# A change to a kernel

A Trainium2 kernel in Tile. Each change is traced through the code before it is run; then its result is given, and at the end why.

## The inputs

From the reference program:

~~~python
D_MODEL = 1024
BATCH = 1
SEQ = 256
DEPTH = 2
GRID_W = 64
CTX_LEN = 256
MIX_WIDTH = D_MODEL
GLA_WIDTH = MIX_WIDTH // 2
GLA_HEADS = 4
GLA_DV = GLA_WIDTH // GLA_HEADS
GLA_DK = GLA_DV // 2
GLA_KDIM = GLA_HEADS * GLA_DK
GLA_GATE_RANK = 16
GLA_GATE_NORM = 16.0
GLA_CHUNK = 64
NA_WIDTH = MIX_WIDTH - GLA_WIDTH
NA_HEADS = 8
NA_DH = NA_WIDTH // NA_HEADS
NA_WIN_H = 8
NA_WIN_W = 16
ROPE_BASE = 10000.0
D_FF = 11 * D_MODEL // 4
N_EXPERTS = 8
TOP_K = 2
D_FF_EXPERT = 7 * D_MODEL // 2
N_DENSE = (DEPTH + 1) // 2
N_MOE = DEPTH // 2
EPS = 1e-6
PROJ_SIZES = (GLA_KDIM, GLA_KDIM, GLA_WIDTH, GLA_WIDTH, 2 * GLA_GATE_RANK, NA_WIDTH, NA_WIDTH, NA_WIDTH)
PROJ_TOTAL = 2 * GLA_KDIM + 2 * GLA_WIDTH + 2 * GLA_GATE_RANK + 3 * NA_WIDTH
kernel_name = "hybrid_gla_natten_moe_dit"
_drawn_inputs = setup_inputs
def setup_inputs(seed: int = 0) -> dict:
    key = jax.random.key(seed)
    ks = jax.random.split(key, 24)
    nrm = lambda k, shape, scale: jax.random.normal(k, shape, jnp.float32) * scale
    D = D_MODEL
    return {
        "x": nrm(ks[0], (BATCH, SEQ, D), 1.0),
        "c": nrm(ks[1], (BATCH, D), 1.0),
        "ctx": nrm(ks[2], (BATCH, CTX_LEN, D), 1.0),
        "c_ctx": nrm(ks[3], (D,), 1.0),
        "w_ada": nrm(ks[4], (DEPTH, D, 6 * D), 0.5 * D ** -0.5),
        "b_ada": nrm(ks[5], (DEPTH, 6 * D), 0.02),
        "g_pre_mix": 1.0 + nrm(ks[6], (DEPTH, D), 0.02),
        "g_post_mix": 1.0 + nrm(ks[7], (DEPTH, D), 0.02),
        "g_pre_ffn": 1.0 + nrm(ks[8], (DEPTH, D), 0.02),
        "g_post_ffn": 1.0 + nrm(ks[9], (DEPTH, D), 0.02),
        "w_in": nrm(ks[10], (DEPTH, D, PROJ_TOTAL), D ** -0.5),
        "gla_w_gate": nrm(ks[11], (DEPTH, 2, GLA_GATE_RANK, GLA_KDIM), GLA_GATE_RANK ** -0.5),
        "gla_b_gate": nrm(ks[12], (DEPTH, 2, GLA_KDIM), 0.1),
        "gla_g_norm": 1.0 + nrm(ks[13], (DEPTH, GLA_DV), 0.02),
        "na_rpb": nrm(ks[14], (DEPTH, NA_HEADS, 2 * NA_WIN_H - 1, 2 * NA_WIN_W - 1), 0.1),
        "w_out": nrm(ks[15], (DEPTH, MIX_WIDTH, D), MIX_WIDTH ** -0.5),
        "ffn_w_gate": nrm(ks[16], (N_DENSE, D, D_FF), D ** -0.5),
        "ffn_w_up": nrm(ks[17], (N_DENSE, D, D_FF), D ** -0.5),
        "ffn_w_down": nrm(ks[18], (N_DENSE, D_FF, D), D_FF ** -0.5),
        "moe_w_router": nrm(ks[19], (N_MOE, D, N_EXPERTS), D ** -0.5),
        "moe_w_gate": nrm(ks[20], (N_MOE, N_EXPERTS, D, D_FF_EXPERT), D ** -0.5),
        "moe_w_up": nrm(ks[21], (N_MOE, N_EXPERTS, D, D_FF_EXPERT), D ** -0.5),
        "moe_w_down": nrm(ks[22], (N_MOE, N_EXPERTS, D_FF_EXPERT, D), D_FF_EXPERT ** -0.5),
    }
def setup_inputs(seed=0):
    import zlib
    import numpy as np
    out = dict(_drawn_inputs(seed))
    spreads = {}
    factors = {'g_post_mix': 2.848, 'na_rpb': 8.0, 'g_pre_ffn': 2.944, 'g_post_ffn': 8.0}
    for name, (base, spread) in spreads.items():
        noise = np.random.default_rng([zlib.crc32(name.encode()), seed]).standard_normal(out[name].shape)
        drawn = base * np.exp(spread * noise) if base else spread * noise
        out[name] = __import__('jax').numpy.asarray(drawn.astype(out[name].dtype))
    for name, factor in factors.items():
        out[name] = (out[name] * factor).astype(out[name].dtype)
    return out
~~~

## The kernel

This version passes the check below. Parts that the changes do not touch are left out, as marked.

~~~python
from contextlib import ExitStack
import numpy as np
import concourse.bass as bass
import concourse.tile as tile
from concourse import mybir
from concourse._compat import with_exitstack
F32 = mybir.dt.float32
F32R = mybir.dt.float32r
I32 = mybir.dt.int32
AF = mybir.ActivationFunctionType
ALU = mybir.AluOpType
AX = mybir.AxisListType
P = 128
D = 1024
KD = D // P
NT = 512
# ... lines 17 to 19 left out
NE = 8
# ... lines 21 to 26 left out
def make_consts():
    i = np.arange(P)
    s, c = i[:, None], i[None, :]
    same = (s // 64) == (c // 64)
    groups = {}
    def put(group, name, a):
        g = groups.setdefault(group, ([], {}))
        at = sum(x.shape[1] for x in g[0])
        a = np.asarray(a, np.float32)
        g[1][name] = (at, a.shape[1])
        g[0].append(a)
    put("base", "ident", np.eye(P))
# ... lines 39 to 41 left out
    put("base", "sel", sel)
    put("base", "one", np.ones((P, 1)))
    put("base", "eps", np.full((P, 1), EPS))
# ... lines 45 to 47 left out
            rot[d + 16, d] = -1.0
        else:
            rot[d - 16, d] = 1.0
    put("mix", "rot", rot)
    t = np.arange(256)
    row, col = (t // 64).astype(np.float32), (t % 64).astype(np.float32)
    inv = np.float32(10000.0) ** (-np.arange(16, dtype=np.float32) / np.float32(16))
    cos, sin = np.zeros((P, 256)), np.zeros((P, 256))
    for d in range(P):
        ang = (row if d % 64 < 32 else col) * inv[d % 16]
        cos[d], sin[d] = np.cos(ang), np.sin(ang)
    put("mix", "cos", cos)
    put("mix", "sin", sin)
    for nm, le, ref in (("F", s <= c, 32), ("B", s >= c, 31)):
        r = (c // 64) * 64 + ref
# ... lines 63 to 68 stand in the diff
    put("moe", "want", np.repeat(np.array([RANKS]), P, 0))
    return {k: (np.ascontiguousarray(np.concatenate(g[0], 1)), g[1]) for k, g in groups.items()}
CONSTS = make_consts()
AHEAD = 3
RANK_UNIT, GATHER_UNIT, ROOM_UNIT, IDS_UNIT = 3, 24, 72, 76
WHOLE_GATHER = 12
RING = 6
@with_exitstack
def kernel_body(ctx: ExitStack, tc: tile.TileContext, A: dict, out: bass.AP):
    nc = tc.nc
    NRAW, NSPL = 5, 3
    def sbuf(**kw):
        return tc.tile_pool(reuse_waits="tile", **kw)
    pers = ctx.enter_context(sbuf(name="pers", bufs=1))
    wp = ctx.enter_context(sbuf(name="wp", bufs=1))
# ... lines 84 to 93 left out
    def banks_of(wide, halves=False):
        class Scope:
            def __enter__(self):
# ... lines 97 to 99 left out
                n = self.held.enter_context(sbuf(name="ps", bufs=8 - 2 * wide, space=space)) if wide < 4 else None
                bank_pool.append((w, n))
            def __exit__(self, *a):
                bank_pool.pop()
                return self.held.__exit__(*a)
        return Scope()
    def ps():
        w, n = bank_pool[-1]
        if n is None:
            return w.tile([P, 1024], F32, tag="psw", name="psw")[:, 0:512]
        return n.tile([P, 512], F32, tag="ps", name="ps")
# ... lines 111 to 114 left out
    def load_consts(pool, group, later=False):
        arr, where = CONSTS[group]
        t = pool.tile([P, arr.shape[1]], F32, name="cst_" + group)
# ... lines 118 to 121 left out
        def get(name, lo=0, n=None):
            o, w = where[name]
            return t[:, o + lo:o + (w if n is None else lo + n)]
        return (get, load) if later else get
# ... lines 126 to 135 left out
    class Stream:
# ... lines 137 to 140 left out
        def load(self, n):
            for k in range(len(self.raw), min(n, len(self.jobs))):
                src, a = self.jobs[k][0]
                self.raw[k] = wraw(src() if callable(src) else src, a, *self.ring[0])
                self.ring.append(self.ring.pop(0))
# ... lines 146 to 154 left out
        def gen(self):
            for k, (_, fn) in enumerate(self.jobs):
                self.prime(k + 1 + self.ahead)
                yield from fn(*self.ready[k])
        def run(self):
            for _ in self.gen():
# ... lines 161 to 167 left out
    def weave(main, filler, each):
        due = 0.0
        for i, _ in enumerate(main):
# ... lines 171 to 174 left out
        for _ in filler:
# ... lines 176 to 181 left out
    def few(gen, n):
        for _ in range(n):
# ... lines 184 to 187 left out
    def rstd_of(pool, ss, n, inv):
# ... lines 189 to 191 left out
        nc.scalar.activation(y, ss, AF.Ln, scale=inv, bias=eps_col)
        nc.scalar.activation(y, y, AF.Exp, scale=-0.5)
        nc.vector.tensor_scalar(out=v, in0=ss, scalar1=-0.5 * inv, scalar2=-0.5 * EPS, op0=ALU.mult, op1=ALU.add)
# ... lines 195 to 199 left out
        nc.vector.scalar_tensor_tensor(out=y, in0=t, scalar=1.5, in1=y, op0=ALU.add, op1=ALU.mult)
# ... lines 201 to 219 left out
    nc.vector.tensor_copy(selbc, B_("sel").unsqueeze(2).to_broadcast([P, 2, P]))
    class Halves:
        def __init__(self, name):
            self.tags = [f"{name}{i}" for i in range(2)]
            self.tiles = [pers.tile([P, KD // 2, NT], F32R, tag=t, name=t) for t in self.tags]
        def __getitem__(self, at):
# ... lines 226 to 229 left out
            return self.tiles[i][p, lo if isinstance(k, int) else slice(lo, hi), t]
        def slots(self, r):
            return self.tiles[0].rearrange("p k t -> p (k t)")[:, r * D:(r + 1) * D].rearrange("p (k s) -> p k s", k=KD)
# ... lines 233 to 245 left out
    nc.vector.tensor_scalar(out=silu, in0=silu, scalar1=1.0, scalar2=None, op0=ALU.add)
# ... lines 247 to 252 left out
    def clear_rel(pool):
        far = pool.tile([P, 6 * 64], F32, name="far")
        nc.gpsimd.memset(far, -1e30)
        for l in range(2):
            nc.gpsimd.dma_start(relD[l].rearrange("h r q x c -> (r q) h (x c)"), far.unsqueeze(1).to_broadcast([P, 8, 6 * 64]))
# ... lines 258 to 268 left out
    def ada_rows(l, j, split=False):
        acc = ps()
        w = A["w_ada"][l]
        for half in range(2):
            raws = [wraw(kview(w, 2 * half + i, slice(j * 512, (j + 1) * 512)), 2) for i in range(2)]
            yield
            for g in range(4):
                nc.tensor.matmul(acc[32 * g:32 * g + 32, :], condS[:, 4 * half + g, :],
                                 raws[g // 2][:, g % 2 * 512:(g % 2 + 1) * 512], start=half == 0, stop=half == 1)
# ... lines 278 to 286 left out
    def ada_cols(l, js):
        def finish(j, rows):
            pc = ps()
# ... lines 290 to 292 left out
            nc.vector.tensor_reduce(out=o, in_=pc.rearrange("p (a g b) -> p a b g", a=4, g=4)[:, :, 0:2, :], axis=AX.X, op=ALU.add)
            nc.vector.tensor_tensor(out=o, in0=o, in1=bcol[:, l, 4 * j:4 * j + 4].unsqueeze(2).to_broadcast([P, 4, 2]), op=ALU.add)
        late = None
        for j in js:
            rows = yield from ada_rows(l, j)
            if late is not None:
# ... lines 299 to 303 left out
    def ada_wide(pool, groups):
        for l, js, conds, done in groups:
            combos = [(j, c) for j in js for c in conds]
            tiles = [pool.tile([P, D], F32, tag="t4", name="sums") for _ in range((len(combos) + 1) // 2)]
            acc = {jc: tiles[i // 2][:, i % 2 * 512:(i % 2 + 1) * 512] for i, jc in enumerate(combos)}
            for j in js:
                for u in range(4):
                    raw = wraw(kview(A["w_ada"][l], u, slice(j * 512, (j + 1) * 512)), 2)
                    yield
                    for kk in (2 * u, 2 * u + 1):
                        for c in conds:
# ... lines 315 to 317 left out
                            else:
                                nc.vector.scalar_tensor_tensor(out=o, in0=i_, scalar=s_, in1=o, op0=ALU.mult, op1=ALU.add)
            yield
            bank = ps()
            for i, jc in enumerate(combos):
                nc.tensor.matmul(bank[32 * i:32 * i + 32, :], ones, acc[jc], start=True, stop=True)
            yield from done(l, js, conds, bank)
    def wide_cols(l, js, conds, bank):
        rows = ad.pool.tile([P, 512], F32, tag="adarows", bufs=2, name="adarows")
        nc.scalar.activation(rows, bank, AF.Copy)
        yield
        pc = ps()
# ... lines 330 to 333 left out
        i_ = pc.rearrange("p (a j x) -> p j a x", a=4, j=n)[:, :, :, 0:33:32] if len(conds) == 2 else \
            pc.rearrange("p (a j x) -> p j a x", a=4, j=n)[:, :, :, 0:1].to_broadcast([P, n, 4, 2])
        b_ = bcol[:, l, 4 * js[0]:4 * js[0] + 4 * n].rearrange("p (j a) -> p j a", j=n)
        for q in range(n):
            nc.vector.tensor_tensor(out=o[:, q], in0=i_[:, q], in1=b_[:, q].unsqueeze(2).to_broadcast([P, 4, 2]), op=ALU.add)
        yield
    gate_rows = dp.tile([2, 512], F32, name="gate_rows")
    def wide_gate(l, js, conds, bank):
        bb, gb = (ad.pool.tile([P, 512], F32, tag=t, bufs=n, name=t) for t, n in (("bb", 2), ("gb", 1)))
        for i, j in enumerate(js):
            r = slice(32 * i, 32 * i + 32)
            nc.gpsimd.dma_start(bb[r], A["b_ada"][l:l + 1, j * 512:(j + 1) * 512].to_broadcast([32, 512]))
            nc.gpsimd.dma_start(gb[r], A["g_post"][2 + l:3 + l, i * 512:(i + 1) * 512].to_broadcast([32, 512]))
        yield
        rows = ad.pool.tile([P, 512], F32, tag="adarows", bufs=2, name="adarows")
        for t, i_ in ((bb, bank), (gb, rows)):
            nc.vector.tensor_tensor(out=rows[0:64], in0=i_[0:64], in1=t[0:64], op=ALU.add if t is bb else ALU.mult)
# ... lines 351 to 353 left out
    def load_gate(gt):
        gt[0] = gtb()
        nc.gpsimd.dma_start(gt[0], gate_rows.rearrange("a b -> (a b)").unsqueeze(0).to_broadcast([P, D]))
        yield
    scales = {}
    def ada_scale(l, which, k=slice(0, KD)):
# ... lines 360 to 364 left out
        nc.vector.scalar_tensor_tensor(out=sc[:, k, :], in0=modc[l][:, base + k.start:base + k.stop, :], scalar=1.0,
                                       in1=gpre[:, 2 * which + l, k].unsqueeze(2).to_broadcast([P, n, 2]),
                                       op0=ALU.add, op1=ALU.mult)
# ... lines 368 to 370 left out
    def ada_gate(l, which, conds, gt):
        for cnd in conds:
            gt[cnd] = gtb()
        for jj in range(2):
# ... lines 375 to 378 left out
            pin(nc.gpsimd.dma_start(bb, A["b_ada"][l:l + 1, j * 512:(j + 1) * 512].to_broadcast([P, 512])))
            gb = ad.pool.tile([P, 512], F32, tag="gb", bufs=1, name="gb")
            pin(nc.gpsimd.dma_start(gb, A["g_post"][2 * which + l:2 * which + l + 1, cols].to_broadcast([P, 512])))
            rows = yield from ada_rows(l, j, True)
            yield
            for cnd in conds:
                pb = ps()
# ... lines 386 to 388 left out
                nc.vector.tensor_tensor(out=o, in0=pb, in1=bb, op=ALU.add)
                nc.gpsimd.tensor_tensor(out=o, in0=o, in1=gb, op=ALU.mult)
            yield
    def norm_x(pool, x, sink=None, junk=None):
        ss = pool.tile([P, 1], F32, tag="n_ss", bufs=2, name="n_ss")
        xn = sink if sink is not None else pool.tile([P, D], F32, tag="t4", name="xn")
        if junk is None:
            junk = pool.tile([P, D], F32, tag="t4", name="junk") if sink is x else xn
        nc.scalar.activation(junk, x, AF.Square, accum_out=ss)
        y = rstd_of(pool, ss, 1, 1.0 / D)
# ... lines 399 to 401 left out
    def norm_T(h, tt, xn, sc, sh):
        cnd = tt // 2
        tok = slice(tt * P, (tt + 1) * P)
        for d4 in range(2):
            pt = ps()
# ... lines 407 to 409 left out
            for e in range(4):
# ... lines 411 to 413 left out
                if e % 2 == 0:
                    nc.vector.tensor_scalar(out=dst, in0=src, scalar1=sc[:, d, cnd:cnd + 1],
                                            scalar2=sh[:, d, cnd:cnd + 1], op0=ALU.mult, op1=ALU.add)
                else:
                    nc.scalar.activation(dst, src, AF.Identity, scale=sc[:, d, cnd:cnd + 1], bias=sh[:, d, cnd:cnd + 1])
            o = (slice(None), slice(4 * d4, 4 * d4 + 4), tok)
# ... lines 420 to 423 left out
    def proj_T(w, c0, nb, toks, after):
        a = 8 // nb
        banks = []
        def part(u, wr, wl, lo, hi):
            if not banks:
                banks.extend(ps() for _ in range(nb))
            for b in range(nb):
# ... lines 431 to 433 left out
                for i in range(a):
                    kk = a * u + i
                    s = slice(i * nb * P + b * P, i * nb * P + (b + 1) * P)
                    mm3(banks[b][:, t], wr[:, s], wl[:, s], HR[:, kk, t], HL[:, kk, t], kk == 0, kk == KD - 1)
                yield
        srcs = [(kview(w, u, slice(c0, c0 + nb * P), a * P), a) for u in range(nb)]
        return srcs, part, lambda: after(banks)
# ... lines 441 to 466 left out
    def proj_tok_jobs(w, c0, tts, lhs, nk, after, tail=0):
        banks = {}
        nu = nk // 2
        held = {}
        def mms(u, wr, wl, tt):
            for k2 in range(2):
# ... lines 473 to 475 left out
                mm3(banks[tt], lr, ll, wr[:, s], wl[:, s], kk == 0, kk == nk - 1)
        def job(u):
            def fn(wr, wl):
                if not banks:
                    banks.update({tt: ps() for tt in tts})
# ... lines 481 to 486 left out
                if u == nu - 1:
                    for tt in tts:
# ... lines 489 to 491 left out
                        after(tt, banks[tt])
# ... lines 493 to 495 left out
    def wide_jobs(w, tts, lhs, nk, after, tail, begin=None, apart=False):
        banks, held = {}, {}
        def mms(kk, wr, wl, tt, parts):
            lr, ll = parts
            t = slice(tt * P, (tt + 1) * P)
            for a_, b_ in ((lr, wr), (lr, wl), (ll, wr)):
                for half in range(2):
                    c = slice(half * 512, (half + 1) * 512)
                    o = banks[tt][half] if apart else banks[tt][:, c]
                    nc.tensor.matmul(o, a_[:, t], b_[:, c], start=kk == 0 and b_ is wr and a_ is lr,
                                     stop=kk == nk - 1 and a_ is ll)
        def job(kk):
            def fn(wr, wl):
                if not banks:
                    banks.update({tt: (ps_half(), ps_half()) if apart else ps2() for tt in tts})
# ... lines 511 to 517 left out
                if kk == nk - 1:
# ... lines 519 to 521 left out
                    for tt in tts:
                        for v in sorted(held):
                            mms(v, held[v][0], held[v][1], tt, held[v][2])
                            if side is not None:
                                next(side, None)
                            yield
                        side = after(tt, banks[tt])
                        yield
            return fn
        return [((w[kk * P:(kk + 1) * P, :].unsqueeze(1), 1), job(kk)) for kk in range(nk)]
    def h_lhs(kk, t):
        return HR[:, kk, t], HL[:, kk, t]
    def post(pool, gt, nxt, early=None):
        def after(tt, bank):
            u = pool.tile([P, D], F32, tag="t4", name="u")
            ss = pool.tile([P, 1], F32, tag="p_ss", bufs=2, name="p_ss")
            keep = keep_order if early and tt == 1 else (lambda ins: ins)
            keep(nc.scalar.activation(u, bank, AF.Square, accum_out=ss))
            keep(nc.vector.tensor_tensor(out=u, in0=bank, in1=gt[tt // 2], op=ALU.mult))
            if early and tt == 0:
                early()
            y = rstd_of(pool, ss, 1, 1.0 / D)
            nc.vector.scalar_tensor_tensor(out=xs[tt], in0=u, scalar=y, in1=xs[tt], op0=ALU.mult, op1=ALU.add)
            return nxt(pool, tt)
        return after
    def gla_parts(l, full, qtts, nq_tok, C, W, mx, gl, nv, o_sb):
        w = A["w_in"][l]
# ... lines 549 to 570 stand in the diff
            wg4 = ge.tile([P, 512], F32, name="wg4")
            nc.sync.dma_start(wg4, A["w_gate4"][l])
            bg = ge.tile([P, 512], F32, name="bg")
            nc.sync.dma_start(bg, A["b_gate"][l:l + 1, :].to_broadcast([P, 512]))
            gn = mx.tile([P, 1], F32, name="gn")
            nc.sync.dma_start(gn, A["g_norm"][l].rearrange("(p a) -> p a", a=1))
            nc.vector.tensor_scalar(out=gn, in0=gn, scalar1=0.5, scalar2=None, op0=ALU.mult)
            st.update(wlr=wlr, wg4=wg4, bg=bg, gn=gn)
        def low_rank(ge):
            plr = ps()
            for kk in range(KD):
                g = kk % 4
                for i, h in enumerate((HR, HL)):
                    nc.tensor.matmul(plr[32 * g:32 * g + 32, :], st["wlr"][:, kk, :], h[:, kk, :].bitcast(F32),
                                     start=kk < 4 and i == 0, stop=kk >= 4 and i == 1)
# ... lines 586 to 588 left out
        def gates(ge):
            gts = []
            yield
            for tt in range(4):
                pz = ps()
                nc.tensor.matmul(pz, st["lrT"][:, tt * P:(tt + 1) * P], st["wg4"], start=True, stop=True)
                z = xs[tt][:, 512:1024] if full else gl.tile([P, 512], F32, name=f"g{tt}")
                e = ge.tile([P, 512], F32, tag="e", bufs=2, name="e")
                nc.vector.tensor_tensor(out=z, in0=pz, in1=st["bg"], op=ALU.add)
# ... lines 598 to 604 left out
        def qk_after(banks):
            st["qT"] = gl.tile([P, 2, nq_tok], F32, name="qT")
            st["kT"] = gl.tile([P, 2, NT], F32, name="kT")
            for b in range(4):
                dst, hpi = (st["qT"], b) if b < 2 else (st["kT"], b - 2)
                n = nq_tok if b < 2 else NT
                if b % 2 == 0:
                    nc.scalar.activation(dst[:, hpi, :n], banks[b][:, :n], AF.Copy, scale=0.125 if b < 2 else 1.0)
                else:
                    nc.vector.tensor_scalar(out=dst[:, hpi, :n], in0=banks[b][:, :n], scalar1=0.125 if b < 2 else 1.0,
                                            scalar2=None, op0=ALU.mult)
        def rope(ge):
            yield
            for nm in ("kT", "qT"):
                dst = st[nm]
                pr = ps()
                for hpi in range(2):
                    nc.tensor.matmul(pr[:, hpi * 256:(hpi + 1) * 256], C("rot"), dst[:, hpi, 0:256], start=True, stop=True)
                rs = ge.tile([P, 2, 256], F32, tag="rope", bufs=1, name="rope")
                nc.vector.tensor_tensor(out=rs, in0=pr.rearrange("p (a t) -> p a t", a=2),
                                        in1=C("sin").unsqueeze(1).to_broadcast([P, 2, 256]), op=ALU.mult)
                lat = dst[:, :, 0:256]
                nc.vector.tensor_tensor(out=lat, in0=lat, in1=C("cos").unsqueeze(1).to_broadcast([P, 2, 256]), op=ALU.mult)
                nc.vector.tensor_tensor(out=lat, in0=lat, in1=rs, op=ALU.add)
                yield
        def v_after(tt, bank):
            nc.scalar.activation(v[tt], bank, AF.Copy)
        def nv_after(tt, bank):
            nc.scalar.activation(nv[tt], bank, AF.Copy)
        def core(gc):
            gts, qT, kT = st["g"], st["qT"], st["kT"]
            order = ([2, 3, 0, 1], [3, 2, 1, 0])
            items = [dict(step=s_, d=d, tt=order[d][s_], out=order[d][s_] in qtts) for s_ in range(4) for d in range(2)]
            obank, seen = {}, {}
            state = [None, None]
            def s0(it):
                g = gts[it["tt"]][:, it["d"] * 256:(it["d"] + 1) * 256]
                hi, lo = it["g"] = [gc.tile([P, 256], F32R, tag=nm, bufs=2, name=nm) for nm in ("ghi", "glo")]
# ... lines 643 to 645 left out
            def s1(it):
                d, tt = it["d"], it["tt"]
                nm = "FB"[d]
                tok = slice(tt * P, (tt + 1) * P)
                g = it["g"]
                pe = ps()
                for i in range(2):
                    nc.tensor.matmul(pe[:, 0:256], W("R" + nm), g[i], start=i == 0, stop=i == 1)
                for hpi in range(2):
                    nc.tensor.transpose(pe[:, 256 + hpi * P:256 + (hpi + 1) * P], kT[:, hpi, tok], ident)
                pb = ps()
                cols, n_, typed = W("T" + nm), 256, lambda ap: ap
                if not it["out"]:
                    first = P + (63 if d == 0 else 0)
                    cols, n_, typed = cols[:, first:first + 65:64].bitcast(F32), 2, lambda ap: ap.bitcast(F32)
                for hpi in range(2):
                    for i in range(2):
                        nc.tensor.matmul(pb[:, hpi * n_:(hpi + 1) * n_], typed(g[i][:, hpi * P:(hpi + 1) * P]), cols,
# ... lines 664 to 673 stand in the diff
                    it["dec"] = lambda hpi, c: E[:, hpi, c:c + 1]
                    return
                E = gc.tile([P, 2, 256], F32, tag="E", bufs=2, name="E")
                pbv = pb.rearrange("p (a t) -> p a t", a=2)
                nc.scalar.activation(E, pbv, AF.Exp)
                En = gc.tile([P, 2, P], F32, tag="ke", bufs=2, name="ke")
                nc.scalar.activation(En, pbv[:, :, 0:P], AF.Exp, scale=-1.0)
                Es = gc.tile([P, 2, 2], F32, tag="Es", bufs=3, name="Es")
# ... lines 682 to 724 stand in the diff
                for i in range(2):
                    cs = [(it, i if it["d"] == 0 else 1 - i) for it in pair]
                    for hpi in range(2):
# ... lines 728 to 763 stand in the diff
                if i + 1 < n:
                    s0(items[i + 1])
                if 0 <= i - 2 < n and i % 2:
                    s3(items[i - 3:i - 1])
                    yield
                if i < n:
                    s1(items[i])
                    yield
                if 0 <= i - 1 < n:
                    s2(items[i - 1])
                    yield
        def r_after(pool):
            def after(tt, bank):
                r = pool.tile([P, 512], F32, tag="r", bufs=2, name="r")
                nc.scalar.activation(r, bank, AF.Tanh, scale=0.5)
                nc.vector.scalar_tensor_tensor(out=r, in0=r, scalar=1.0, in1=bank, op0=ALU.add, op1=ALU.mult)
                nc.vector.tensor_tensor(out=o_sb[tt], in0=o_sb[tt], in1=r, op=ALU.mult)
# ... lines 781 to 783 left out
    def natt(l, full, C, first, nq, nk, nv, done):
        parts, lows = {}, {}
        def prep(b):
            pool = na if b % 2 else first[0].pool
            K2 = [pool.tile([P, NT], F32R, tag=f"K2{j}", bufs=1, name=f"K2{j}") for j in range(2)]
            Q2 = [pool.tile([P, nq.shape[2]], F32R, tag=f"Q2{j}", bufs=1, name=f"Q2{j}") for j in range(2)]
            if pool not in lows:
                lows[pool] = [pool.tile([P, nq.shape[2]], F32R, name=f"ql{j}") for j in range(2)]
# ... lines 792 to 809 left out
        def n1(it):
# ... lines 811 to 814 left out
            pS = ps()
            K2, Q2, ql = parts[b]
            tok = slice(cx * 256 + qt * P, cx * 256 + (qt + 1) * P)
            nc.tensor.matmul(pS[:, :n], Q2[j][:, tok], K2[j][:, NT - n:NT], start=True, stop=False)
            nc.tensor.matmul(pS[:, :n], ql[j][:, tok], K2[j][:, NT - n:NT], start=False, stop=True)
            if cx == int(full) and j == 1 and qt == 1 and b < 2:
                prep(b + 2)
            if not cx:
                nc.vector.tensor_tensor(out=pS[:, 0:256], in0=pS[:, 0:256],
                                        in1=Bt[b][:, j, 2 - 2 * qt:6 - 2 * qt, :].rearrange("p x c -> p (x c)"), op=ALU.add)
            nm = na.tile([P, 1], F32, tag="nm", bufs=5, name="nm")
            nc.vector.tensor_reduce(out=nm, in_=pS[:, :n], axis=AX.X, op=ALU.max, negate=True)
            pr = na.tile([P, 512], F32, tag="p", bufs=4, name="p")
            rs = na.tile([P, 1], F32, tag="rs", bufs=5, name="rs")
            nc.scalar.activation(pr[:, :n], pS[:, :n], AF.Exp, bias=nm, accum_out=rs)
# ... lines 830 to 835 left out
        def n2(it):
# ... lines 837 to 841 left out
            pt = ps()
# ... lines 843 to 846 left out
        def n3(it):
# ... lines 848 to 851 left out
            pts = [PTs.pop((b, cx, jj)) for jj in range(2)]
            bank = ps()
            for i, kb in enumerate(kbs):
                for jj in range(2):
                    h = 2 * b + jj
                    nc.tensor.matmul(bank[64 * jj:64 * jj + 64, 0:256], nv[kb][:, h * 64:(h + 1) * 64], pts[jj][:, i, :],
                                     start=i == 0, stop=i == len(kbs) - 1)
            done(b, cx, bank)
# ... lines 860 to 879 left out
    def mixer(l, fill_core, fill_na, out_w, qk=None, wx=None):
# ... lines 881 to 884 left out
        if full:
            o_sb = {tt: xs[tt][:, 0:512] for tt in range(4)}
        else:
            o_sb = {tt: xs[2][:, tt * 512:(tt + 1) * 512] for tt in range(2)}
        with banks_of(0), sbuf(name="mx", bufs=1) as mx:
            C, load_mix = load_consts(mx, "mix", later=True)
            arr, where = CONSTS["gla"]
            sums = mx.tile([P, arr.shape[1]], F32R, name="sums")
            def W(name, lo=0, n=None):
                o, w_ = where[name]
                return sums[:, o + lo:o + (w_ if n is None else lo + n)]
            def load_C():
                load_mix()
                raw = wp.tile([P, 1024], F32, tag="raw", bufs=NRAW, name="raw")
                nc.sync.dma_start(raw[:, :arr.shape[1]], A["c_gla"])
                nc.vector.tensor_copy(sums, raw[:, :arr.shape[1]])
# ... lines 901 to 906 left out
            def na_done(b, cx, bank):
                t = slice(cx * 256, cx * 256 + 256)
                nc.scalar.activation(HR[:, 4 + b, t], bank[:, 0:256], AF.Copy)
                nc.vector.tensor_tensor(out=HL[:, 4 + b, t], in0=bank[:, 0:256], in1=HR[:, 4 + b, t].bitcast(F32),
# ... lines 911 to 913 left out
            with sbuf(name="gl", bufs=1) as gl:
                G = gla_parts(l, full, qtts, nq_tok, C, W, mx, gl, nv, o_sb)
# ... lines 916 to 934 left out
                def nk_after(b0):
                    def after(banks):
                        for i in range(2):
                            nc.scalar.activation(nk[:, b0 + i, :], banks[i], AF.Copy)
                    return after
                def nq_after(b0):
                    def after(banks):
                        for i in range(2):
                            nc.scalar.activation(nq[:, b0 + i, :], banks[i][:, :nq_tok], AF.Copy, scale=0.125)
# ... lines 944 to 951 left out
                with sbuf(name="gc", bufs=1) as gc:
                    weave(G["core"](gc), chain(Stream(jobs).gen(), fill_core), 1)
                    na_prep(0)
                    sr.prime(3)
            def o_turn(tt):
                pt = ps()
                for b in range(4):
                    nc.tensor.transpose(pt[:, b * P:(b + 1) * P], o_sb[tt][:, b * P:(b + 1) * P], ident)
# ... lines 960 to 977 left out
    class Out:
# ... lines 979 to 989 left out
        def run(self, after, begin=log_tables):
# ... lines 991 to 994 left out
        def places(self):
            return [self.pool.tile([P, D], F32, tag="wl", bufs=KD - NSPL, name="hs") for _ in range(2)]
    NF = FF // P
    class Dense:
        def __init__(self, *first):
# ... lines 1000 to 1002 left out
            def keep(f0):
                def after(banks):
                    res[f0] = list(banks)
                return after
            def both(f0):
                def after(banks):
                    for b in range(2):
                        hid = self.hid[f0 + b]
                        nc.scalar.activation(hid, res[f0][b], AF.Silu)
                        nc.vector.tensor_tensor(out=hid, in0=hid, in1=banks[b], op=ALU.mult)
                return after
            specs = [[(wg, f0 * P, 2, [NT] * 2, keep(f0)), (wu, f0 * P, 2, [NT] * 2, both(f0))] for f0 in range(0, NF, 2)]
            self.head = Stream(halves_jobs(specs[0], *first))
# ... lines 1016 to 1042 left out
    NFB = FFE // 512
    class Router:
        def __init__(self, mo, mg, M, sc, sh):
            self.mo, self.mg, self.M = mo, mg, M
# ... lines 1047 to 1050 left out
            nc.vector.tensor_tensor(out=self.wsc[:, :, 0:NE], in0=wro, in1=sc[:, :, 0:1].to_broadcast([P, KD, NE]), op=ALU.mult)
            nc.vector.tensor_tensor(out=wro, in0=wro, in1=sh[:, :, 0:1].to_broadcast([P, KD, NE]), op=ALU.mult)
            wsh = mo.tile([P, NE], F32, name="wsh")
            nc.vector.tensor_reduce(out=wsh, in_=wro.rearrange("p k e -> p e k"), axis=AX.X, op=ALU.add)
            self.wsh = wsh
            self.ones = mo.tile([P, P], F32R, name="onesr")
            nc.vector.tensor_scalar(out=self.ones, in0=M("iota"), scalar1=0.0, scalar2=1.0, op0=ALU.mult, op1=ALU.add)
# ... lines 1058 to 1071 left out
        def norm_sq(self, tt, junk):
            self.ss = self.mo.tile([P, 1], F32, tag="n_ss", bufs=2, name="n_ss")
# ... lines 1074 to 1081 left out
        def rows_lo(self, tt, c=slice(0, D)):
# ... lines 1083 to 1166 left out
        def rank(self, pool):
# ... lines 1168 to 1173 left out
            at = mo.tile([P, n * n], F32, name="at")[:, 0:n * n].rearrange("p (a b) -> p a b", a=n)
# ... lines 1175 to 1182 left out
            self.T = mo.tile([P, 7, NE], F32, name="T")
# ... lines 1184 to 1206 left out
    class Experts:
# ... lines 1208 to 1221 left out
        def one_hot(self, es, tts=(0, 1)):
            R, mg = self.R, self.R.mg
            for tt in tts:
                G = mg.tile([P, 3, P], F32R, tag=f"G{tt}", name=f"G{tt}")
                for i, e in enumerate(es):
                    pos, sel, _ = self.of(e, tt)
# ... lines 1228 to 1260 left out
        def first(self, tt, ds, part):
# ... lines 1262 to 1337 left out
        def expert(self, e):
# ... lines 1339 to 1408 left out
            def dn(fb, j):
                first, last = fb == 0 and j == 0, fb == NFB - 1 and j == 3
# ... lines 1411 to 1443 left out
        def seen(self, src, a):
# ... lines 1445 to 1447 left out
        def scatter(self, e, ys):
# ... lines 1449 to 1455 left out
            def late():
                GT, acc = self.GT[e], self.sums
                for tt in range(2):
                    wsel = self.of(e, tt)[2]
                    for half in range(2):
                        c = slice(half * 512, (half + 1) * 512)
                        r, n = (slice(half * HALF, (half + 1) * HALF), 0) if small else (slice(0, P), half)
                        pa = ps()
# ... lines 1464 to 1474 left out
    def moe(gt_mix, gt_out, out_w):
# ... lines 1476 to 1479 left out
        with sbuf(name="mo", bufs=1) as mo:
            M = load_consts(mo, "moe")
            with sbuf(name="mg", bufs=1) as mg:
                R = Router(mo, mg, M, sc, sh)
                E = Experts(R, False, sc, sh, acc)
# ... lines 1485 to 1488 left out
                first = len(st.ring)
# ... lines 1490 to 1514 left out
                def post1(tt, bank):
                    u = xs[2]
                    ss = mo.tile([P, 2], F32, tag="p_ss", bufs=2, name="p_ss")
# ... lines 1518 to 1571 left out
            with banks_of(0), sbuf(name="fin", bufs=1) as fin:
                rm.close()
                u = [fin.tile([P, D], F32, name=f"f_u{tt}") for tt in range(2)]
                ss = [fin.tile([P, 1], F32, name=f"f_ss{tt}") for tt in range(2)]
# ... lines 1576 to 1583 left out
                with tc.If(most > 512):
                    with sbuf(name="mg2", bufs=1) as mg, sbuf(name="mw2", bufs=1) as mw:
# ... lines 1586 to 1590 left out
                        E = Experts(R, True, sc, sh, acc)
                        E.mw = E.ml = mw
                        E.rest_pos = [mw.tile([P, NE], F32, name=f"rest{tt}") for tt in range(2)]
# ... lines 1594 to 1627 left out
    def start(sp, xT, srcs, part, end):
        raws, acc, ss = {}, {}, []
# ... lines 1630 to 1825 left out
~~~

## The check

Each version is built for the chip and then run in the instruction-level simulator with its race detector on. The run must end, and the outputs must be finite and agree with the reference within bounds. A version can fail by a data race, a semaphore race, a deadlock, NaN or inf, wrong values, a read of memory that it has not written, or a refusal by the build. The simulator fills memory that was never written with NaN and refuses most reads of bytes that still belong to an earlier tile. Tile gives a tile its slot at its first write; tiles of one tag take their slots in the order in which the code first writes them, while other ready work may be reordered; a deadlock over slots is found when the kernel is built.

## Change 1, to the kernel above

~~~diff
--- before.py
+++ after.py
@@ -63,6 +63,7 @@
         le_ref = (s <= r) if nm == "F" else (s >= r)
         put("gla", "T" + nm, np.concatenate([(same & le) * 1.0 - (same & le_ref) * 1.0, (same & le) * 1.0], 1) / 16.0)
         put("gla", "R" + nm, (same & ~le) / 16.0)
+        put("gla", "M" + nm, le[:64, :64][i % 64] / 16.0)
     put("moe", "tri", s < c)
     put("moe", "iota", np.repeat(i[None, :], P, 0))
     put("moe", "fold", (s % 32) == np.arange(NE)[None, :])
@@ -549,22 +550,10 @@
         st = {}
         v4 = gl.tile([P, 4, 512], F32, name="v4")
         v = [v4[:, tt, :] for tt in range(4)]
-        zero = {}
-        def zt(nm, shape, n):
-            tiles = [gl.tile(shape, F32, name=f"{nm}_{i}") for i in range(n)]
-            for t in tiles:
-                nc.gpsimd.memset(t, 0.0)
-            zero[nm] = [tiles, 0]
-        def zget(nm):
-            z = zero[nm]
-            z[1] += 1
-            return z[0][(z[1] - 1) % len(z[0])]
-        zt("klz", [P, 2, 256], 2)
-        zt("qez", [P, 2, 2, P], 2)
-        zt("aT0", [P, 4, P], 1)
-        zt("aT1", [P, 4, P], 1)
-        zt("S0", [P, 2, 2, P], 2)
-        zt("S1", [P, 2, 2, P], 2)
+        keep = {}
+        for d in range(2):
+            keep[d] = gl.tile([P, 2, 2, P], F32, name=f"aT{d}")
+            nc.gpsimd.memset(keep[d], 0.0)
         def gates_load(ge):
             wlr = ge.tile([P, KD, 32], F32, name="wlr")
             nc.sync.dma_start(wlr, A["w_lr"][l])
@@ -664,10 +653,8 @@
                                          start=i == 0, stop=i == 1)
                 et = gc.tile([P, 256], F32, tag="et", bufs=2, name="et")
                 nc.scalar.activation(et, pe[:, 0:256], AF.Exp)
-                it["klz"] = klz = zget("klz")
-                for c in range(2):
-                    r = slice(64 * c, 64 * c + 64)
-                    nc.vector.tensor_tensor(out=klz[r, c, :], in0=pe[r, 256:512], in1=et[r, :], op=ALU.mult)
+                it["kl"] = et
+                nc.vector.tensor_tensor(out=et, in0=pe[:, 256:512], in1=et, op=ALU.mult)
                 if not it["out"]:
                     E = gc.tile([P, 2, 2], F32, tag="Es", bufs=3, name="Es")
                     nc.scalar.activation(E, pb[:, 0:4].rearrange("p (a t) -> p a t", a=2), AF.Exp)
@@ -682,43 +669,47 @@
                 at = P + (63 if d == 0 else 0)
                 nc.vector.tensor_copy(Es, E[:, :, at:at + 65:64])
                 it["dec"] = lambda hpi, c: Es[:, hpi, c:c + 1]
-                it["qez"] = qez = zget("qez")
-                for c in range(2):
-                    r = slice(64 * c, 64 * c + 64)
-                    nc.vector.tensor_tensor(out=qez[r, :, c, :], in0=qT[r, :, tok], in1=E[r, :, 0:P], op=ALU.mult)
+                it["qe"] = qe = gc.tile([P, 2, P], F32, tag="qe", bufs=2, name="qe")
+                nc.vector.tensor_tensor(out=qe, in0=qT[:, :, tok], in1=E[:, :, 0:P], op=ALU.mult)
                 it["ke"] = En
                 nc.vector.tensor_tensor(out=En, in0=kT[:, :, tok], in1=En, op=ALU.mult)
                 it["qb"] = qb = gc.tile([P, 2, P], F32, tag="qb", bufs=3, name="qb")
                 nc.gpsimd.tensor_tensor(out=qb, in0=qT[:, :, tok], in1=E[:, :, P:2 * P], op=ALU.mult)
+            half = [slice(0, 64), slice(64, P)]
             def s2(it):
                 d, tt = it["d"], it["tt"]
+                banks = [ps() for _ in range(2)]
+                it["pdv"] = pdv = [b_[:, 0:256].rearrange("p (a t) -> p a t", a=2) for b_ in banks]
                 if it["out"]:
-                    pa = ps()
+                    pa = [b_[:, 256:384].rearrange("p (a t) -> p a t", a=2) for b_ in banks]
                     for hpi in range(2):
-                        nc.tensor.matmul(pa[:, hpi * 256:(hpi + 1) * 256], it["ke"][:, hpi, :],
-                                         it["qez"][:, hpi].rearrange("p a t -> p (a t)"), start=True, stop=True)
-                    it["aT"] = aT = zget(f"aT{d}")
-                    nc.vector.copy_predicated(aT, W("T" + "FB"[d], P, P).bitcast(I32).unsqueeze(1).to_broadcast([P, 4, P]),
-                                              pa.rearrange("p (a t) -> p a t", a=4))
-                pd = ps()
-                it["pdv"] = pdv = pd.rearrange("p (a c t) -> p a c t", a=2, c=2)
-                for c in range(2):
-                    for h in range(4):
-                        nc.tensor.matmul(pdv[64 * (h % 2):64 * (h % 2) + 64, h // 2, c, :],
-                                         it["klz"][:, c, h * 64:(h + 1) * 64], v[tt][:, h * P:(h + 1) * P],
-                                         start=True, stop=True)
+                        for c in range(2):
+                            for a in range(2):
+                                nc.tensor.matmul(pa[a][half[c], hpi, :], it["ke"][half[a], hpi, half[c]],
+                                                 it["qe"][half[a], hpi, half[c]], start=True, stop=True)
+                    it["aT"] = aT = keep[d]
+                    mask = W("M" + "FB"[d]).bitcast(I32).unsqueeze(1).to_broadcast([P, 2, 64])
+                    for c in range(2):
+                        for a in range(2):
+                            nc.vector.copy_predicated(aT[half[c], :, a, half[c]], mask[half[c]], pa[a][half[c]])
+                for h in range(4):
+                    for c in range(2):
+                        nc.tensor.matmul(pdv[c][half[h % 2], h // 2, :], it["kl"][half[c], h * 64:(h + 1) * 64],
+                                         v[tt][half[c], h * P:(h + 1) * P], start=True, stop=True)
+            def o_bank(tt, a):
+                return obank[tt // 2][a][:, tt % 2 * 256:(tt % 2 + 1) * 256].rearrange("p (h t) -> p h t", h=2)
             def values(it):
                 d, tt = it["d"], it["tt"]
                 if it["out"]:
-                    first = tt not in obank
+                    first = tt // 2 not in obank
                     if first:
-                        obank[tt] = ps()
-                        seen[tt] = 0
-                    seen[tt] += 1
-                    ob = obank[tt]
-                    for h in range(4):
-                        nc.tensor.matmul(ob[:, h * P:(h + 1) * P], it["aT"][:, h, :], v[tt][:, h * P:(h + 1) * P],
-                                         start=first and h == 0, stop=False, skip_group_check=True)
+                        obank[tt // 2] = [ps() for _ in range(2)]
+                    seen[tt] = seen.get(tt, 0) + 1
+                    for a in (1, 0):
+                        for hpi in range(2):
+                            h = 2 * hpi + a
+                            nc.tensor.matmul(o_bank(tt, a)[:, hpi, :], it["aT"][:, hpi, a, :], v[tt][:, h * P:(h + 1) * P],
+                                             start=first and hpi == 0, stop=False, skip_group_check=True)
             def s3(pair):
                 for it in pair:
                     values(it)
@@ -728,36 +719,36 @@
                         for it, c in cs:
                             S = state[it["d"]]
                             if it["out"] and S is not None:
-                                nc.tensor.matmul(obank[it["tt"]][64 * c:64 * c + 64, hpi * 256:(hpi + 1) * 256],
-                                                 it["qb"][:, hpi, 64 * c:64 * c + 64], S[:, hpi].rearrange("p a t -> p (a t)"),
-                                                 start=False, stop=False, skip_group_check=True)
+                                for a in range(2):
+                                    nc.tensor.matmul(o_bank(it["tt"], a)[half[c], hpi, :], it["qb"][half[a], hpi, half[c]],
+                                                     S[half[a], hpi, :], start=False, stop=False, skip_group_check=True)
                     for it, c in cs:
                         if it["step"] < 3 or i == 0:
                             advance(it, c)
                 for it in pair:
-                    if it["out"] and seen[it["tt"]] == 2 and it["tt"] in obank:
-                        normalise(it["tt"], obank.pop(it["tt"]))
+                    if it["out"] and seen[it["tt"]] == 2:
+                        seen[it["tt"]] = 3
+                        normalise(it["tt"])
             def advance(it, c):
                 d = it["d"]
-                S, Sn = state[d], zget(f"S{d}")
-                for hpi in range(2):
-                    for h in range(2):
-                        r = slice(64 * h, 64 * h + 64)
-                        if S is None:
-                            nc.vector.tensor_copy(Sn[r, hpi, h, :], it["pdv"][r, hpi, c, :])
-                        else:
-                            nc.vector.scalar_tensor_tensor(
-                                out=Sn[r, hpi, h, :], in0=S[r, hpi, h, :], scalar=it["dec"](hpi, c)[r],
-                                in1=it["pdv"][r, hpi, c, :], op0=ALU.mult, op1=ALU.add)
+                S, Sn = state[d], gc.tile([P, 2, P], F32, tag=f"S{d}", bufs=2, name=f"S{d}")
+                if S is None:
+                    nc.vector.tensor_copy(Sn, it["pdv"][c])
+                else:
+                    for hpi in range(2):
+                        nc.vector.scalar_tensor_tensor(out=Sn[:, hpi, :], in0=S[:, hpi, :], scalar=it["dec"](hpi, c),
+                                                       in1=it["pdv"][c][:, hpi, :], op0=ALU.mult, op1=ALU.add)
                 state[d] = Sn
-            def normalise(tt, bank):
-                ob = bank.rearrange("p (h t) -> p h t", h=4)
-                o4 = o_sb[tt].rearrange("p (h t) -> p h t", h=4)
-                nc.scalar.activation(o4, ob, AF.Square)
+            def normalise(tt):
+                o4 = o_sb[tt].rearrange("p (h a t) -> p a h t", a=2, t=P)
+                for a in range(2):
+                    nc.scalar.activation(o4[:, a], o_bank(tt, a), AF.Square)
                 ss = gc.tile([P, 4], F32, tag="g_ss", bufs=1, name="g_ss")
-                nc.vector.tensor_reduce(out=ss, in_=o4, axis=AX.X, op=ALU.add)
+                nc.vector.tensor_reduce(out=ss, in_=o_sb[tt].rearrange("p (h t) -> p h t", h=4), axis=AX.X, op=ALU.add)
                 y = rstd_of(gc, ss, 4, 1.0 / P)
-                nc.vector.tensor_tensor(out=o4, in0=ob, in1=y.unsqueeze(2).to_broadcast([P, 4, P]), op=ALU.mult)
+                for a in range(2):
+                    nc.vector.tensor_tensor(out=o4[:, a], in0=o_bank(tt, a),
+                                            in1=y[:, a:4:2].unsqueeze(2).to_broadcast([P, 2, P]), op=ALU.mult)
             n = len(items)
             s0(items[0])
             for i in range(n + 2):
~~~

### Trace

1. The hunks, in order.
- Constants: adds "MF" and "MB", each `le[:64, :64][i % 64] / 16.0`, shape [128, 64], to group "gla"; `sums` and the `raw` load widen by 128 columns.
- `gla_parts` head: the zeroed rings klz, qez, aT0/1, S0/1 and their GpSimd memsets go; `keep[d]`, [P,2,2,P], one per direction, is zeroed instead.
- `s1`: `et` (tag et, bufs 2) is multiplied in place and becomes `it["kl"]`.
- `s1`: new `qe` (tag qe, bufs 2, [P,2,P]).
- `s2`: two PSUM banks per item, always; `pdv[c]` is columns 0:256 of bank c, `pa[a]` columns 256:384 of bank a; matmuls contract over 64 partitions.
- `values`, `o_bank`: `obank` keyed by `tt // 2`, two banks per pair, never popped; new `start` rule.
- `s3`, `advance`, `normalise`: state matmul split by `a`; `S{d}` becomes a tag with bufs 2; new views.

2. Does the gla group fit `raw`, [P, 1024]? TF 256 + RF 128 + MF 64 + TB 256 + RB 128 + MB 64 = 896 columns, against 768 before. Lines 64 to 69 hold every printed put of that group. 896 ≤ 1024, so it fits. `W("MF")` is written by `tensor_copy(sums, ...)` with the rest. Non-zero entries are 1/16, a non-zero I32 pattern.

3. Mask meaning. Row p of M is `le[p % 64, 0:64]`, that is key p%64 against query column c. The old mask `(same & le)` on diagonal block c holds the same values. `mask[half[c]]`, `aT[half[c], :, a, half[c]]` and `pa[a][half[c]]` are all [64,2,64] and start at partition 64c. The two SBUF operands share a start quadrant. Off-diagonal blocks of `aT` keep the memset zeros, and each direction always uses the same mask, so masked positions stay zero on every trip.

4. `et` in place: `in0=pe[:, 256:512]` is the single PSUM input, `in1=et`, exact overlap. `kl[half[c]]` holds chunk c's tokens, which the zero-padded klz selected before. Slot life: written in s1(i), last read in s2(i) during iteration i+1, after s1(i+1) takes the second slot. s1(i+2) needs the first slot in iteration i+2, by which time s2(i) is issued. Two slots suffice; `qe` has the same life, like `ke`.

5. Row tiles and banks. The Trainium skill, "PSUM — Partial Sum Buffer", says different row tiles must not write one bank at once, and that a first matmul clears the written-bits of the whole bank on the quadrants it writes. `pa[a]` contracts over `half[a]` and writes bank a. `pdv[c]` contracts over `half[c]` and writes bank c. Bank 0 therefore sees only row tile 0:64, bank 1 only 64:128. In `s3` the state matmul with `qb[half[a]]`, `S[half[a]]` writes `o_bank(tt, a)`, bank a again. The `values` matmuls use all 128 rows on those banks; the Trainium skill, "TensorE: Matmul & The Clock Gate", states matmuls start and end in program order. All s2 matmuls are start and stop, so cleared bits harm nothing.

6. Written before read in s2 banks. `pa[a]`: c = 0,1 and hpi = 0,1 cover 128 partitions by 128 columns. `pdv[c]`: h = 0..3 writes partitions `half[h%2]`, block h//2, covering [128,2,128]. Row `64a + dk` of block hpi is head 2hpi+a, matching the partition layout of `dec` and `qb`. `Sn` is written whole, by the copy or by two hpi operations.

7. Accumulation in `obank`, full layer. Items: (tt2,F),(tt3,B),(tt3,F),(tt2,B),(tt0,F),(tt1,B),(tt1,F),(tt0,B). Step 0: item tt2 has `first`; for a=1 then a=0, hpi 0 has start on all 128 partitions and clears that bank; hpi 1 finds clear bits at columns 128:256 and overwrites. Item tt3 has `first` false, writes columns 256:512 with bits clear, and overwrites. State is None at i=0; at i=1 the state matmuls add onto set bits. Step 1 adds throughout; `seen` reaches 2 for both, both normalise, and `seen = 3` blocks a repeat. Steps 2 and 3 repeat this on `obank[0]`. In the other layer only tt0, tt1 are outputs and follow the same path. No second start lands on an open bank.

8. `S{d}` slots. `advance` writes Sn while reading S: two live tiles. The third write needs the first tile released; its readers are the state matmuls issued before the second advance and that advance itself. Both precede it in code, so two slots do.

9. `normalise`. `o_sb` column index is (hpi·2 + a)·128, head 2hpi+a, and `o4[:, a]` is [P,2,P] like `o_bank`. `ss` runs over heads 0..3; `y[:, a:4:2]` picks heads a, a+2, that is hpi 0,1. The Square covers all 512 columns before the reduce.

10. PSUM slots, pool of 8 under `banks_of(0)`. Iteration i odd runs s3(items i-3, i-2), then s1(i), then s2(i-1). Before s3 at i=3: s2(0) and s2(1) banks live, 4; pe(2), pb(2) are freed by s1's own readers. s3 writes obank, 6. Advances at i=0 free the `pdv[c]` bank of each item, those at i=1 the rest, so s1(3) starts from 2 and takes 2. s2(2) adds 2; i=4: s1(4) 2 transient, s2(3) 2: obank 2 + 4 held, peak 8 if s1(4) is unreleased, yet its release needs nothing later. i=5: s3 frees everything, normalise releases `obank[1]`. i=7: 4 held + 2 new obank. The core's blocking need is 6 at s3 and 2+2+2 = 6 at s1(4), then 6 at s2(3).

11. Old count for comparison: after s2, `pa` was freed at once and `pd` held one bank per item, so 2 pd + 2 obank = 4 held, and `pe`,`pb` on top at s1(4): obank 2 + pd(2) 1 + 2 = 5. The new core needs 6, leaving 2 banks for the woven filler. `nk_after` and `nq_after` read `banks[i]` for i in 0..1, so those jobs hold 2 banks across yields: 6 + 2 = 8. The `jobs` list and `fill_core` are in lines left out, so a larger filler holding cannot be counted.

12. Last trip: step 3, i=1 skips `advance`, so one pdv bank per item goes unread by it; it was written and read by `copy_predicated`, and its release needs no later work.

13. Removed memsets carried GpSimd edges for tiles now gone; SBUF use falls in `gl` and grows by 6 KiB per partition in `gc`.

14. Weighing. Values, coverage and bits agree with the old computation. The riskiest access is tt3 or tt1 entering a shared bank without start, closed by `start=first and hpi == 0` clearing the whole bank. The open risk is slot pressure at exactly 8, then a race report on mixed row tiles. The forecast is a pass.

Verdict before the run: it passes the check (chance of passing: 70 in 100).

### Result

The version passed the check. It also gave the right result on a Trainium2 chip.

## Why change 1 passed

A near version failed with a data race:

~~~text
PsumBankConflict: PSUM bank conflict (core 0): PE WRITE(ps_1126) and the earlier PE WRITE(ps_1126) both use PSUM bank 7, partitions 64-95, and nothing orders them: the earlier instruction is PE instruction #524 and engine PE is only synchronized with PE instructions through #488. PSUM collision: two Tensor Engine matmuls from different row tiles (stationary operands at SBUF partitions 64 and 0, tiling mode 64x64) write the same PSUM bank quadrant (partitions 64-127 and 64-127) without ordering. The PE array runs different row tiles of one tiling mode concurrently; on trn2 this is NRT error 1004 (PSUM_COLLISION) at 4 or more fp32 columns per matmul and silently wrong sums at 1-2 columns.
[cut]
~~~

From that version to this one:

~~~diff
--- before.py
+++ after.py
@@ -553,5 +553,5 @@
         keep = {}
         for d in range(2):
-            keep[d] = gl.tile([P, 2, 2, 64], F32, name=f"aT{d}")
+            keep[d] = gl.tile([P, 2, 2, P], F32, name=f"aT{d}")
             nc.gpsimd.memset(keep[d], 0.0)
         def gates_load(ge):
@@ -689,7 +689,8 @@
                                                  it["qe"][half[a], hpi, half[c]], start=True, stop=True)
                     it["aT"] = aT = keep[d]
-                    for a in range(2):
-                        nc.vector.copy_predicated(aT[:, :, a, :], W("M" + "FB"[d]).bitcast(I32).unsqueeze(1).to_broadcast([P, 2, 64]),
-                                                  pa[a])
+                    mask = W("M" + "FB"[d]).bitcast(I32).unsqueeze(1).to_broadcast([P, 2, 64])
+                    for c in range(2):
+                        for a in range(2):
+                            nc.vector.copy_predicated(aT[half[c], :, a, half[c]], mask[half[c]], pa[a][half[c]])
                 for h in range(4):
                     for c in range(2):
@@ -708,8 +709,6 @@
                         for hpi in range(2):
                             h = 2 * hpi + a
-                            for c in range(2):
-                                nc.tensor.matmul(o_bank(tt, a)[half[c], hpi, :], it["aT"][half[c], hpi, a, :],
-                                                 v[tt][half[c], h * P:(h + 1) * P], start=first and hpi == 0, stop=False,
-                                                 skip_group_check=True)
+                            nc.tensor.matmul(o_bank(tt, a)[:, hpi, :], it["aT"][:, hpi, a, :], v[tt][:, h * P:(h + 1) * P],
+                                             start=first and hpi == 0, stop=False, skip_group_check=True)
             def s3(pair):
                 for it in pair:
~~~

The change drops the zero-padded operands and contracts over 64 partitions, so matmuls from row tiles 0 and 64 appear. The deciding rule: two TensorE writes from different row tiles of one tiling mode must not share a bank quadrant unordered. The message states it, and the Trainium skill, "PSUM — Partial Sum Buffer", agrees.

The code gives each bank one 64-row tile: `pa[a]` contracts over `half[a]`, `pdv[c]` over `half[c]`, and the state matmul with `it["qb"][half[a], hpi, half[c]]` writes `o_bank(tt, a)`.

The weak place is `values`. The near version wrote `o_bank(tt, a)[half[c], hpi, :]` from `it["aT"][half[c], hpi, a, :]`, stationary at partition 64c. In bank a = 0, its c = 1 matmul (stationary at 64, output 64-127) shares quadrants with the state matmul for a = 0, c = 1 (stationary at 0, output 64-127). The message names partitions 64 and 0 and mode 64x64 but no source lines; of the printed matmuls only this pair puts both row tiles into partitions 64-127 of one PSUM tile, and the repair changes no other matmul than the one in `values`.

This version contracts `it["aT"][:, hpi, a, :]` over all 128 rows into `o_bank(tt, a)[:, hpi, :]`. The tile `[P, 2, 2, P]`, zeroed by `nc.gpsimd.memset(keep[d], 0.0)` and written only at `aT[half[c], :, a, half[c]]`, keeps the cross-chunk blocks at zero. The chip run gave the right result.

The trace in hindsight. Step 5 decided it by pairing each bank with one row tile; its appeal to program order for `values` is weak, since the same appeal would have cleared the near version, whose row tiles of one tiling mode run concurrently. What clears `values` here is that a 128-row matmul is not a row tile of the 64x64 mode.

Step 12 is loose in "one pdv bank per item goes unread by it; it was written and read by `copy_predicated`". That holds of the bank, whose `pa` columns 256:384 `copy_predicated` reads; the skipped `pdv` columns 0:256 have no reader.

Step 13's "grows by 6 KiB" stands: `qe` 2 × 1024 B plus `S0` and `S1` 2 × 2 × 1024 B gives 6144 B.

Step 11 rested on left-out `jobs` and `fill_core`; the pass settles PSUM slot pressure and the row-tile doubt.

To carry over. When a change splits a 128-row contraction into 64-row halves, list for every PSUM bank the tiling mode and the start partition of the stationary operand of each matmul that writes it, and check that no quadrant receives unordered writes from both row tiles of one tiling mode.
